# A change to a kernel

A Trainium2 kernel in raw Bass. Each change is traced through the code before it is run; then its result is given, and at the end why.

## The inputs

From the reference program:

~~~python
D_MODEL = 1024
BATCH = 1
SEQ = 256
DEPTH = 2
HEAD_DIM = 64
DIL_PAIRS = ((128, 1), (512, 4), (2048, 16))
N_DIL_GROUPS = len(DIL_PAIRS)
DIL_HEADS_PER_GROUP = 4
DIL_HEADS = N_DIL_GROUPS * DIL_HEADS_PER_GROUP
SB_HEADS = 4
DIL_WIDTH = DIL_HEADS * HEAD_DIM
SB_WIDTH = SB_HEADS * HEAD_DIM
DIL_OUT_WIDTH = DIL_HEADS_PER_GROUP * HEAD_DIM
N_BRANCHES = 2
IN_COLS = 3 * DIL_WIDTH + 3 * SB_WIDTH + N_BRANCHES * D_MODEL
D_FF = 2816
CONV_WIDTH = 3
ROPE_THETA = 500000.0
ROPE_DIM = HEAD_DIM // 4
Q_BLOCK = 128
NORM_EPS = 1e-5
MAX_POS_OFFSET = 4096
MASK_VALUE = -1e30
CHUNK = 64
N_MEM = 256
EPS = 1e-6
NEG_INF = -1e30
H_A = 8
DH_A = 64
D_LAT = 128
H_IDX = 8
DH_IDX = 64
TOPK_MAX = 256
H_B = 4
DH_B = 64
H_C = 16
H_C_KV = 2
G_C = H_C // H_C_KV
DH_C = 64
WINDOW = 128
WIN_CHUNKS = WINDOW // CHUNK
BAND = (WIN_CHUNKS + 1) * CHUNK
H_X = 4
DH_X = 64
D_FF_2 = 4 * D_MODEL
N_BUCKETS = 32
MAX_DIST = 1024
H_BIAS = H_A + H_B + H_C
N_EVEN = (DEPTH + 1) // 2
N_ODD = DEPTH // 2
def setup_inputs(seed=0):
    out = dict(first_inputs(seed))
    for name, value in second_inputs(seed + 1).items():
        if name != "x":
            out[name + "_2"] = value
    return out
def setup_inputs(seed=0):
    import zlib
    import numpy as np
    out = dict(_drawn_inputs(seed))
    spreads = {}
    factors = {'od_sinks_2': 8.0}
    for name, (base, spread) in spreads.items():
        noise = np.random.default_rng([zlib.crc32(name.encode()), seed]).standard_normal(out[name].shape)
        drawn = base * np.exp(spread * noise) if base else spread * noise
        out[name] = __import__('jax').numpy.asarray(drawn.astype(out[name].dtype))
    for name, factor in factors.items():
        out[name] = (out[name] * factor).astype(out[name].dtype)
    return out
~~~

## The kernel

This version passes the check below. Parts that the changes do not touch are left out, as marked.

~~~python
from contextlib import ExitStack
import concourse.bass as bass
import numpy as np
from concourse import mybir
F32 = mybir.dt.float32
F32R = mybir.dt.float32r
BF16 = mybir.dt.bfloat16
I32 = mybir.dt.int32
ALU = mybir.AluOpType
ACT = mybir.ActivationFunctionType
AX = mybir.AxisListType
P = 128
TT = 2
SEQ = TT * P
D = 1024
KD = D // P
DEPTH = 2
HD = 64
DIL = (1, 4, 16)
DIL_WINDOW = (128, 512, 2048)
NG, HG = 3, 4
QKV1 = 3072
GC = 256
# ... lines 24 to 32 left out
HA, HB, HC, HX = 8, 4, 16, 4
# ... lines 34 to 42 left out
NBIAS = HA + HB + HC
# ... lines 44 to 62 left out
M_COLS = 3 * P + 3 * SEQ
BAND_SKEW = 16
# ... lines 65 to 67 left out
def shape_constants():
# ... lines 69 to 73 left out
    q = np.arange(SEQ)
    c[:, C_SBM:C_SBM + SEQ] = BIG * (i[:, None] >= q[None, :])
    c[:, C_SBM + SEQ:C_SBM + SEQ + P] = BIG * (i[:, None] >= i[None, :])
# ... lines 77 to 87 left out
    for qt in range(TT):
        nk = P * (qt + 1)
        for g in range(NG):
            gap = (qt * P + i)[:, None] - np.arange(nk)[None, :]
            ok = (gap >= 0) & (gap <= DIL_WINDOW[g]) & (gap % DIL[g] == 0)
            at = (0, 3 * P)[qt] + g * nk
            m[:, at:at + nk] = BIG * ~ok
# ... lines 95 to 118 left out
def build_network(nc, a, out):
    plan = Plan()
    def rows(w, k0, kc, c0, n):
        return w[k0 * P:(k0 + kc) * P, c0:c0 + n].rearrange("(k p) n -> p k n", p=P)
    def wide(w, c0, n, ks=(0, KD // 2)):
        return [(KD // 2, n, [(0, n, rows(w, k, KD // 2, c0, n))]) for k in ks]
# ... lines 125 to 127 left out
    for l in range(DEPTH):
# ... lines 129 to 134 left out
        for j in range(QKV1 // 512):
            plan.job(("in1", l, j), wide(w, 512 * j, 512))
# ... lines 137 to 146 left out
        for j in range(2):
            plan.job(("out1", l, j), wide(a["w_out"][l], 512 * j, 512))
# ... lines 149 to 167 left out
    for l in range(DEPTH):
        even = l % 2 == 0
        for g in range(4):
            plan.group(("mem", l, g), "split")
        plan.job(("kv", l), wide(a["xa_wkv_2"][l], 0, 512))
        for g in range(4):
            plan.group(("x2", l, g), "split")
        w, cols = (a["ev_w_in_2"][0], EV_COLS) if even else (a["od_w_in_2"][0], OD_COLS)
        for j in IN2_ORDER[l % 2]:
            plan.job(("in2", l, j), wide(w, 512 * j, min(512, cols - 512 * j)))
        for keys in (EVEN_GROUPS if even else ODD_GROUPS).values():
# ... lines 179 to 182 left out
        w = a["ev_w_out_2"][0] if even else a["od_w_out_2"][0]
        for j in range(2):
            plan.job(("out2", l, j), wide(w, 512 * j, 512, O2_CHUNKS[l % 2]))
# ... lines 186 to 188 left out
        plan.job(("wq", l), wide(a["xa_wq_2"][l], 0, 256))
# ... lines 190 to 194 left out
        for b in range(2):
            plan.job(("w1", l, b), wide(a["mlp_w1_2"][l], MB * b, MB))
        for b in range(NMB):
            for g in range(2):
                plan.group(("tm", l, b, g), "split")
            if b + 2 < NMB:
                plan.job(("w1", l, b + 2), wide(a["mlp_w1_2"][l], MB * (b + 2), MB))
# ... lines 202 to 212 left out
    GAIN_ROWS = 18
# ... lines 214 to 219 left out
    with ExitStack() as ctx:
        def sb(name, shape, dt=F32):
            return ctx.enter_context(nc.sbuf_tensor(name, shape, dt))
        def sem(name):
            return ctx.enter_context(nc.semaphore(name))
# ... lines 225 to 229 left out
        ahi = sb("ahi", [P, KD, SEQ], F32R)
        alo = sb("alo", [P, KD, SEQ], F32R)
        mhi = sb("mhi", [P, KD, SEQ], F32R)
        mlo = sb("mlo", [P, KD, SEQ], F32R)
        proj = sb("proj", [P, TT, QKV1])
        region = sb("region", [P, 7296])
        qT = sb("qT", [P, 16, SEQ])
        work = sb("work", [P, 4608])
        o_nat = sb("o_nat", [P, TT, D])
# ... lines 239 to 246 left out
        sel = sb("sel", [P, 3 * P], BF16)
        ident_b = sb("ident_b", [P, P], BF16)
# ... lines 249 to 251 left out
        ps = ctx.enter_context(nc.psum_tensor("ps", [P, 8, 512], F32))
# ... lines 253 to 321 left out
        at_s = sem("at_s")
        at_t = sem("at_t")
        at_e = sem("at_e")
# ... lines 325 to 365 left out
        def unit(qt, slot, w, parts, bias, pv, o_bank, o_col, sel_mask=None):
            return dict(qt=qt, slot=slot, w=w, parts=parts, bias=bias, pv=pv, o_bank=o_bank, o_col=o_col, sel=sel_mask)
        def half(i):
            return 64 * (i % 2)
        def dilated_units():
            us = []
            for qt in range(TT):
                nk = P * (qt + 1)
                for h in range(HG):
                    parts, pv = [], []
                    for g in range(NG):
                        i = g * HG + h
                        b = half(i)
                        parts.append((g * nk, nk, qT[b:b + 64, i // 2, qt * P:qt * P + P], qT[b:b + 64, 6 + i // 2, 0:nk]))
                        pv += [proj[:, s, 1536 + i * HD:1536 + i * HD + HD] for s in range(qt + 1)]
                    at = (0, 3 * P)[qt]
                    us.append(unit(qt, h, 3 * nk, parts, dil_mask[:, at:at + 3 * nk], pv, 6, (qt * HG + h) * HD))
            return us
        def head_unit(qt, q, k, nk_of, bias, v, slot, o, masked):
            nk = nk_of(qt)
            return unit(qt, slot, nk, [(0, nk, q(qt), k(nk))], bias(qt, nk), [v(s) for s in range(nk // P)], *o(qt),
                        sel[:, (0, P)[qt]:(0, P)[qt] + nk] if masked else None)
# ... lines 388 to 391 left out
        def band_of(h):
            return lambda qt, nk: band[:, h, SEQ - nk:SEQ]
        def even_heads():
            hs = []
            for i in range(2 * HB):
                b = half(i)
                hs.append((lambda qt, i=i, b=b: qT[b:b + 64, i // 2, qt * P:qt * P + P],
                           lambda nk, i=i, b=b: qT[b:b + 64, 4 + i // 2, 0:nk], causal, band_of(HA + i // 2),
                           lambda s, i=i: proj[:, s, 2248 + P * (i // 2):2248 + P * (i // 2) + P], i, out_at(P * i), False))
            return hs
        def dsa_heads():
            hs = []
            for i in range(HA):
                b = half(i)
                hs.append((lambda qt, i=i, b=b: qT[b:b + 64, 8 + i // 2, qt * P:qt * P + P],
                           lambda nk, i=i, b=b: qT[b:b + 64, 12 + i // 2, 0:nk], causal, band_of(i),
                           lambda s, i=i: proj[:, s, HD * i:HD * i + HD], 2 * HB + i, out_at(HD * i), True))
# ... lines 409 to 413 left out
                hs.append((lambda qt, i=i, b=b: qT[b:b + 64, i // 2, qt * P:qt * P + P],
                           lambda nk, kv=kv, b=b: qT[b:b + 64, 8 + kv, 0:nk], causal, band_of(i),
                           lambda s, kv=kv: proj[:, s, 1152 + HD * kv:1152 + HD * kv + HD], i, out_at(HD * i), False))
            return hs
        def cross_heads():
            hs = []
            for i in range(HX):
                b = half(i)
                hs.append((lambda qt, i=i, b=b: qT[b:b + 64, i // 2, qt * P:qt * P + P],
                           lambda nk, i=i, b=b: qT[b:b + 64, 2 + i // 2, 0:nk], lambda qt: SEQ, lambda qt, nk: None,
                           lambda s, i=i: kvn[:, s, 256 + HD * i:256 + HD * i + HD], i, out_at(HD * i), False))
            return hs
        stages = []
        for l in range(DEPTH):
            stages.append((("dil", l), dilated_units()))
        for l in range(DEPTH):
            if l % 2 == 0:
# ... lines 431 to 437 stand in the diff
        units_of = {}
        for k, us in stages:
            for d in us:
                d["wide"] = us[-1]["w"] > SEQ
            first_unit[k], units_of[k] = n_units, us
            n_units += len(us)
        def copies(u):
            return u // 2 + 1, (u + 1) // 2
        def wait_copied(eng, u):
            d, s = copies(u)
            if u % 2 == 0:
                eng.wait_ge(at_yd, d)
            else:
                eng.wait_ge(at_ya, s)
        def x_count(what, l=0):
            if what == "mix":
                return 2 * (2 * l + 1)
# ... lines 455 to 468 left out
        def evs_act(l, what, b=None):
            per1 = 2 * (6 + NFB)
            if b is not None:
# ... lines 472 to 481 left out
        for l in range(DEPTH):
            order += [("dsa", l)] if l % 2 == 0 else [("odd a", l), ("odd b", l)]
            order.append(("cross", l))
        o_counts = {k: 2 * (i + 1) for i, k in enumerate(order)}
        rs_count, total = {}, 0
        for k in norms:
            total += 1
            rs_count[k] = total
        def sbk(h):
            return work[:, 3072 + 384 * h:3072 + 384 * (h + 1)]
        def sba(h):
            return work[:, 1536 + 384 * h:1536 + 384 * (h + 1)]
        def sbz(h):
            return work[:, 384 * h:384 * (h + 1)]
        def kdup2(tt, kv):
            return kdup[:, (2 * tt + kv) * P:(2 * tt + kv + 1) * P]
        def lag_of(key):
            return 2 if key[0] == "dil" else 3
        def slots_of(key):
            return 2 if key[0] == "dil" else 4
# ... lines 502 to 507 stand in the diff
            return ps[:, 4 + u % 2, 0:d["w"]]
        def bank_of(key):
            if key[0] == "qk2" and key[2] in (2, 3):
                return {2: 7, 3: 3}[key[2]]
            return 4 + plan.groups[key] % 2
        def group_ready(eng, key):
            eng.wait_ge(pe_grp, plan.groups[key] + 1)
        @block.sync
        def _(sp):
            sp.dma_start(ident, a["cst"][:, C_ID:C_ID + P]).then_inc(ident_in, 16)
            sp.dma_start(x[:], a["x"][0].rearrange("(t p) d -> p t d", p=P)).then_inc(x_in, 16)
            sp.dma_start(gain_rows[0:2, :], a["norm_mix"]).then_inc(gains_in, 16)
            sp.dma_start(gain_rows[2:4, :], a["norm_ffn"]).then_inc(gains_in, 16)
            sp.dma_start(gain_rows[4:16, :], a["norm_g_2"].rearrange("l i d -> (l i) d")).then_inc(gains_in, 16)
            sp.dma_start(gain_rows[16:18, :], a["xa_mem_norm_2"]).then_inc(gains_in, 16)
            for n in range(NCH):
                kc, cols, srcs = plan.chunks[n]
# ... lines 525 to 533 left out
                for c0, w, src in srcs:
                    sp.dma_start(dst[:, :, c0:c0 + w], src).then_inc(landed[n % RAW], 16)
# ... lines 536 to 539 left out
        def _(pool):
# ... lines 541 to 545 left out
            def root(key, n_sums, mean=False, src=None, dst=None):
# ... lines 547 to 553 left out
                src = ss[:, i, 0:TT] if src is None else src
                dst = rstd[:, i, 0:TT] if dst is None else dst
# ... lines 556 to 560 left out
            def band_load(h0, n):
                for i in range(BAND_LOADS):
                    at = BAND_SKEW * i
                    src = bass.AP(band_dram.tensor, h0 * line + P - 1 - at, [[PITCH, BAND_SKEW], [line, n], [1, SEQ]])
                    pool.dma_start(band[at:at + BAND_SKEW, 0:n, :], src).then_inc(band_in, 16)
# ... lines 566 to 578 left out
            band_load(0, HA + HB)
            pool.wait_ge(pe_grp, plan.groups["mix", DEPTH - 1, 3] + 1)
            pool.dma_start(o_nat[:], a["mem_2"][0].rearrange("(t p) d -> p t d", p=P)).then_inc(mem_in, 16)
# ... lines 582 to 592 left out
            pool.dma_start(uv.rearrange("p (h d) -> p h d", h=HA), a["ev_a_w_uv_2"][0].rearrange("h l d -> l h d")).then_inc(small_w_in, 16)
            for l in range(DEPTH):
# ... lines 595 to 598 left out
                if l % 2 == 0:
# ... lines 600 to 605 left out
                    parts = [[o_nat[:, qt, c0:c0 + 512].rearrange("p (h d) -> p h d", d=P) for c0 in (512, 0)] for qt in range(TT)]
                    for qt, (o, t) in enumerate(parts):
# ... lines 608 to 611 left out
                    for o, t in parts:
                        step(nc.gpsimd.tensor_tensor(o, o, subln.unsqueeze(1).to_broadcast([P, HB, P]), ALU.mult))
                    pool.wait_ge(diff_sum, TT * (l // 2 + 1))
                    mean, r = small[:, 2:2 + TT, 0:HB], small[:, 4:4 + TT, 0:HB]
                    keep = (1.0 - LAM_INIT) ** 2
                    step(nc.gpsimd.tensor_scalar(mean, mean, 1.0 / (P * keep), EPS2 / keep, ALU.mult, ALU.add))
                    step(nc.gpsimd.tensor_tensor(r, mean, small[:, 0, 0:TT * HB].rearrange("p (t h) -> p t h", t=TT), ALU.pow))
                    for qt, (o, t) in enumerate(parts):
                        nc.gpsimd.tensor_tensor(o, o, r[:, qt].unsqueeze(2).to_broadcast([P, HB, P]), ALU.mult).then_inc(diff_ready, 1)
                for k, key in enumerate(("y2", "yx", "ym")):
                    if key == "ym" and l + 1 < DEPTH:
                        band_load(HA + HB, HC)
                        pool.dma_start(o_nat[:], a["mem_2"][0].rearrange("(t p) d -> p t d", p=P)).then_inc(mem_in, 16)
# ... lines 625 to 631 left out
        def _(pe):
            def half_chunk(n, h, hi, lo, k0, outs, first, final, stream=None, at=(0, 0)):
                kc, cols, _ = plan.chunks[n]
# ... lines 635 to 641 left out
                for tt in range(TT):
                    rows_ = slice(tt * P, tt * P + P)
                    for k in range(kh):
                        kx = k0 + h * kh + k
                        for c0, w, bank in outs[tt]:
                            o = ps[:, bank, at[tt]:at[tt] + w]
                            nc.tensor.matmul(o, hi[:, kx, rows_], wh[:, k, c0:c0 + w], start=first and h == 0 and k == 0 and (tt == 0 or at[1] == 0),
                                             stop=False)
                        for c0, w, bank in outs[tt]:
                            o = ps[:, bank, at[tt]:at[tt] + w]
                            nc.tensor.matmul(o, hi[:, kx, rows_], wl[:, k, c0:c0 + w], start=False, stop=False)
                        for c0, w, bank in outs[tt]:
                            o = ps[:, bank, at[tt]:at[tt] + w]
                            mm = nc.tensor.matmul(o, lo[:, kx, rows_], wh[:, k, c0:c0 + w], start=False,
                                                  stop=final and h == 1 and k == kh - 1 and (tt == 1 or at[1] == 0))
                    mm.then_inc(pe_out, 1)
# ... lines 658 to 666 left out
            def column_chunk(n, hi, lo, k0, bank, first):
                for c in range(2):
                    for h in range(2):
# ... lines 670 to 673 left out
                        for tt in range(TT):
                            xh, xl = (t[:, k0 + h, tt * P:tt * P + P] for t in (hi, lo))
                            o = ps[:, bank(tt, c), :]
                            nc.tensor.matmul(o, xh, wh, start=first and h == 0, stop=False)
                            nc.tensor.matmul(o, xh, wl, start=False, stop=False)
                            mm = nc.tensor.matmul(o, xl, wh, start=False, stop=h == 1)
                            if c == 1:
                                mm.then_inc(pe_out, 1)
                            elif h == 1:
                                mm.then_inc(cols_out, 1)
# ... lines 684 to 694 left out
            def group_bank(key):
# ... lines 696 to 702 left out
                return ps[:, bank_of(key), :]
            def turn_blocks(key, srcs):
                bank = group_bank(key)
                for j, src in enumerate(srcs):
                    mm = nc.tensor.transpose(bank[:, j * P:j * P + P], src, ident)
                mm.then_inc(pe_grp, 1)
            def stream(tag, l, src, ready, gs=(0, 1, 2, 3)):
                turned, waited = [0], [0]
                def turn_to(i):
                    while turned[0] <= min(i, 3):
                        t = turned[0]
                        if t % 2 == 0:
                            ready(t // 2)
                        g = gs[t]
                        turn_blocks((tag, l, g), [src[:, tt, (2 * g + b) * P:(2 * g + b + 1) * P] for b in range(2) for tt in range(TT)])
                        turned[0] += 1
                def need(i):
                    while waited[0] <= i:
                        turn_to(waited[0] + 1)
                        pe.wait_ge(grp_dve, plan.by_number[plan.groups[tag, l, gs[waited[0]]]][2])
                        waited[0] += 1
                return dict(turn_to=turn_to, need=need, place=gs.index)
            def x_half(n):
                return lambda h: pe.wait_ge(x_ready, n - 1 + h)
# ... lines 727 to 744 stand in the diff
                    back = 1 if wide_units else 2
                    if u >= back:
                        wait_copied(pe, u - back)
                    for b in range(d["w"] // P):
                        at = b * P
                        o = ps[:, 4 + at // 512, at % 512:at % 512 + P] if wide_units else ps[:, 4 + u % 2, at:at + P]
                        mm = nc.tensor.transpose(o, step_of(1536, u, d)[:, at:at + P], ident)
                    mm.then_inc(at_x, 1)
                def values(i):
                    u, d = u0 + i, us[i]
                    wait_copied(pe, u)
                    vw = d["pv"][0].shape[-1]
                    o = ps[:, d["o_bank"], d["o_col"]:d["o_col"] + vw]
                    for b, v in enumerate(d["pv"]):
                        mm = nc.tensor.matmul(o, eT[:, u % 2, b * P:b * P + P], v, start=b == 0, stop=b == len(d["pv"]) - 1)
# ... lines 760 to 766 stand in the diff
                    if lag + 1 <= i:
                        values(i - lag - 1)
                    if each:
                        each(i)
            def memory_stream(l):
                sm = stream("mem", l, o_nat, lambda h: pe.wait_ge(mem_in, 16 * (l + 1)))
                sm["turn_to"](1)
                return sm
            pe.wait_ge(ident_in, 16)
            pe.wait_ge(gains_in, 16 * 4)
            bank = group_bank("gains")
            for k in range(KD):
                mm = nc.tensor.transpose(bank[:, k * GAIN_ROWS:(k + 1) * GAIN_ROWS], gain_rows[:, k * P:k * P + P], ident[0:GAIN_ROWS, 0:GAIN_ROWS])
            mm.then_inc(pe_grp, 1)
            def turn_conv():
                pe.wait_ge(cst_in, 16)
                pe.wait_ge(rows_in, 16 * 3)
                bank = group_bank("conv")
                for k in range(FF1 // P):
                    mm = nc.tensor.transpose(bank[:, k * 8:(k + 1) * 8], conv_rows[:, k * P:k * P + P], ident[0:8, 0:8])
                mm.then_inc(pe_grp, 1)
# ... lines 788 to 790 left out
            for l in range(DEPTH):
                sx = stream("x1", l, x, x_half(x_count("ffn", l - 1)) if l else lambda h: pe.wait_ge(x_in, 16))
                def turn_qk(g):
                    c0 = 2 * P * g if g < 6 else 2304 + 2 * P * (g - 6)
                    turn_blocks(("qk1", l, g), [proj[:, tt, c0 + b * P:c0 + (b + 1) * P] for b in range(2) for tt in range(TT)])
# ... lines 796 to 818 left out
                for h in range(HG):
                    b, blk = half(h), 12 + h // 2
                    z = ps[:, h, 0:384]
                    nc.tensor.matmul(z[:, 0:SEQ], qT[b:b + 64, blk + 2, 0:P], qT[b:b + 64, blk, :], start=True, stop=True)
                    nc.tensor.matmul(z[:, SEQ:384], qT[b:b + 64, blk + 2, P:SEQ], qT[b:b + 64, blk, P:SEQ], start=True, stop=True).then_inc(sb_z, 1)
                for f in (2, 3, 4):
                    gate_half(f)
                for h in range(HG):
                    pe.wait_ge(sb_keep, HG * l + h + 1)
                    keep = sbk(h)
                    c = ps[:, h, 0:384]
                    nc.tensor.matmul(c[:, 0:P], tri, keep[:, 0:P], start=True, stop=True)
                    nc.tensor.matmul(c[:, P:SEQ], tri, keep[:, P:SEQ], start=True, stop=False)
                    nc.tensor.matmul(c[:, P:SEQ], ones, keep[:, SEQ:384], start=False, stop=True)
                    nc.tensor.matmul(c[:, SEQ:384], tri, keep[:, SEQ:384], start=True, stop=True).then_inc(sb_sum, 1)
                gate_half(5)
                for h in range(HG):
# ... lines 836 to 838 left out
                    nc.tensor.matmul(ps[:, 6, h * HD:(h + 1) * HD], att[:, 0:P], v[0], start=True, stop=True)
                    at = (HG + h) * HD
                    nc.tensor.matmul(ps[:, 6, at:at + HD], att[:, P:SEQ], v[0], start=True, stop=False)
                    nc.tensor.matmul(ps[:, 6, at:at + HD], att[:, SEQ:384], v[1], start=False, stop=True).then_inc(sb_o, 1)
                def turn_branch(g):
                    c0 = 512 * ("a", "b").index(g)
                    turn_blocks(("y1", l, g), [o_nat[:, tt, c0 + b * P:c0 + (b + 1) * P] for b in range(2) for tt in range(TT)])
# ... lines 846 to 849 left out
                def between_heads(i):
# ... lines 851 to 853 left out
                    if 0 <= h < 2:
                        if h == 0:
                            pe.wait_ge(at_t, first_unit["dil", l] + len(units_of["dil", l]))
# ... lines 857 to 865 left out
                sx = stream("mix", l, o_nat, lambda h: pe.wait_ge(mixed, 4 * l + 2 * h + 2))
# ... lines 867 to 891 left out
            for l in range(DEPTH):
                even = l % 2 == 0
                sx = stream("x2", l, x, x_half(x_count("final") if l == 0 else x_count("ym", l - 1)))
                wide_job(("kv", l), ahi, alo, [6, 7], stream=sm, before={3: lambda: sx["turn_to"](1)})
                cols = EV_COLS if even else OD_COLS
                order = IN2_ORDER[l % 2]
                def blocks_of(c0):
                    return [proj[:, tt, c0 + b * P:c0 + (b + 1) * P] for b in range(2) for tt in range(TT)]
                def taken(*k):
                    pe.wait_ge(grp_act, plan.by_number[plan.groups[(k[0], l) + k[1:]]][1])
                def even_group(k):
# ... lines 903 to 921 left out
                    elif k[0] == "idx":
# ... lines 923 to 926 left out
                        for i in range(2):
                            h = 4 * (g // 2) + g % 2 + 2 * i
                            b = half(h)
                            mm = nc.tensor.matmul(bank[:, i * SEQ:i * SEQ + nk], qiT[b:b + 64, h // 2, qt * P:qt * P + P],
                                                  kicT[b:b + 64, 0, 0:nk], start=True, stop=True)
                        mm.then_inc(pe_grp, 1)
                    elif k[0] == "ka":
# ... lines 934 to 936 left out
                        for b in range(2):
                            mm = nc.tensor.matmul(bank[:, b * SEQ:(b + 1) * SEQ], ukT[:, 2 * k[1] + b, :], kicT[:, 1, :], start=True, stop=True)
                        mm.then_inc(pe_grp, 1)
# ... lines 940 to 950 left out
                def groups_at(s):
                    for k in (EVEN_GROUPS if even else ODD_GROUPS).get(s, ()):
                        (even_group if even else odd_group)(k)
# ... lines 954 to 961 left out
                for s in range(4 * last + (0 if even else 1)):
# ... lines 963 to 967 left out
                if even:
# ... lines 969 to 971 left out
                    def even_waits(i):
# ... lines 973 to 980 left out
                        if i + 1 == 4 * HB:
                            pe.wait_ge(sel_ready, TT)
                        if i == 4 * HB + lag_of(("even", l)):
                            pe.wait_ge(diff_taken, 2 * TT)
                    attention(("even", l), even_waits)
                else:
# ... lines 987 to 997 left out
                    attention(("odd", l), odd_waits)
                so = stream("o2", l, o_nat, lambda h: pe.wait_ge(diff_ready, TT * (l // 2 + 1)) if even and h == 0 else pe.wait_ge(
                    o_ready, o_counts["dsa" if even else ("odd a", "odd b")[h], l]),
# ... lines 1001 to 1011 left out
                turn_blocks(("ox", l), [o_nat[:, tt, b * P:(b + 1) * P] for b in range(2) for tt in range(TT)])
# ... lines 1013 to 1035 left out
        def _(act):
# ... lines 1037 to 1042 left out
            def split_half(m_last):
                while n_split[0] <= min(m_last, 2 * NCH - 1):
                    m = n_split[0]
                    n, h = divmod(m, 2)
                    kc, cols, _ = plan.chunks[n]
# ... lines 1048 to 1058 left out
            def scaled(key, norm, dst, n, banks, func=ACT.Copy, signal=ev_act):
                act.wait_ge(rstd_ready, rs_count[norm])
                for tt in range(TT):
                    product(key, tt)
                    nc.scalar.activation(dst(tt), ps[:, banks[tt], 0:n], func, scale=rstd[:, NORM[norm], tt:tt + 1]).then_inc(signal, 1)
            def stream_hi(tag, l, hi, row=None, gs=range(4)):
                for g in gs:
                    key = (tag, l, g)
                    group_ready(act, key)
                    bank = ps[:, bank_of(key), :]
                    if row is None:
                        nc.scalar.copy(hi[:, 2 * g:2 * g + 2, :].rearrange("p b n -> p (b n)"), bank).then_inc(grp_act, 1)
                    else:
                        nc.scalar.activation(hi[:, 2 * g, :], bank[:, 0:SEQ], ACT.Copy, scale=gains[:, 2 * g, row:row + 1])
                        nc.scalar.activation(hi[:, 2 * g + 1, :], bank[:, SEQ:512], ACT.Copy,
                                             scale=gains[:, 2 * g + 1, row:row + 1]).then_inc(grp_act, 1)
            def take(key, dst, scale=1.0, cols=512, func=ACT.Copy):
                group_ready(act, key)
                bank = ps[:, bank_of(key), 0:cols]
                nc.scalar.activation(dst, bank, func, scale=scale).then_inc(grp_act, 1)
            def blocks(t, b0, n=2):
                return t[:, b0:b0 + n, :].rearrange("p b n -> p (b n)")
            def attention(key, each=None):
                us, u0 = units_of[key], first_unit[key]
                n, lag, slots = len(us), lag_of(key), slots_of(key)
                for i in range(n + lag):
                    if each:
                        each(i)
                    if i < n:
                        u, d = u0 + i, us[i]
                        act.wait_ge(at_t, u + 1)
# ... lines 1090 to 1094 left out
                    if i >= lag and (u0 + i - lag) % 2 == 1:
                        u, d = u0 + i - lag, us[i - lag]
# ... lines 1097 to 1110 left out
            nc.scalar.copy(ident_b[:], ident)
            take("gains", gains[:].rearrange("p k r -> p (k r)"), cols=KD * GAIN_ROWS)
            act.wait_ge(grp_act, plan.by_number[plan.groups["gains"]][1])
            def take_conv():
                take("conv", conv[:].rearrange("p k r -> p (k r)"), cols=8 * (FF1 // P))
                group_ready(act, "bias")
                nc.scalar.activation(band_rows, ps[0:NBIAS, 4 + plan.groups["bias"] % 2, :], ACT.Copy, scale=-1.0).then_inc(grp_act, 1)
            for l in range(DEPTH):
                m0 = 2 * plan.jobs["in1", l, 0][0]
                for g in range(4):
                    stream_hi("x1", l, ahi, row=gain_row["x1", l], gs=(g,))
                    split_half(m0 + (g if g < 2 else g + 2))
# ... lines 1123 to 1196 left out
            def squares(job, key, l, banks=yb, cs=(0, 1)):
                i = NORM[key, l]
                for c in cs:
                    for tt in range(TT):
                        product(job(c), tt, c)
                        nc.scalar.activation(junk_act[:, 2 * c + tt, :], ps[:, banks(tt, c), :], ACT.Square, scale=D ** -0.5,
                                             accum_out=ss[:, i, 2 * c + tt:2 * c + tt + 1]).then_inc(ss_ready, 1)
            for l in range(DEPTH):
                even = l % 2 == 0
# ... lines 1206 to 1212 left out
                cols = EV_COLS if even else OD_COLS
# ... lines 1214 to 1217 left out
                def even_take(k):
                    key = (k[0], l) + k[1:]
                    if k[0] == "idx":
# ... lines 1221 to 1223 left out
                        t = qt * (HA // 2) + g
                        if t >= 2:
                            act.wait_ge(idx_used, t - 1)
                        src = ps[:, bank_of(key), :].rearrange("p (h n) -> p h n", h=2)[:, :, 0:nk]
# ... lines 1228 to 1231 left out
                    elif k[0] == "ki":
                        take(key, kicT[:, 0, :], cols=SEQ)
                    elif k[0] == "ck":
                        take(key, kicT[:, 1, :], cols=SEQ)
# ... lines 1236 to 1250 left out
                def takes_at(s):
                    for k in (EVEN_GROUPS if even else ODD_GROUPS).get(s, ()):
                        (even_take if even else odd_take)(k)
                for s in range(last + (1 if even else 2)):
# ... lines 1255 to 1259 left out
                def last_product(i):
                    if i == 1 and even:
# ... lines 1262 to 1264 left out
                    if i == 11 and not even:
                        takes_at(99)
                if even:
                    act.wait_ge(lam_arg, 2)
                    nc.scalar.activation(small[:, 7, 0:2], small[:, 6, 0:2], ACT.Exp).then_inc(lam_exp, 1)
                    attention(("even", l), each=last_product)
                else:
                    def sink_share(part):
                        heads = slice(8 * part, 8 * part + 8)
                        for qt in range(TT):
                            act.wait_ge(sink_arg, 2 * part + qt + 1)
                            nc.scalar.activation(small[:, 12 + qt, heads], small[:, 14 + qt, heads], ACT.Exp).then_inc(sink_exp, 1)
# ... lines 1277 to 1280 left out
                    attention(("odd", l), each=odd_between)
# ... lines 1282 to 1339 left out
        def _(dve):
# ... lines 1341 to 1350 left out
            def split_half(m_last):
                while n_split[0] <= min(m_last, 2 * NCH - 1):
                    m = n_split[0]
                    n, h = divmod(m, 2)
                    kc, cols, _ = plan.chunks[n]
# ... lines 1356 to 1364 left out
            def group_bank(key):
                return ps[:, bank_of(key), :]
            def hi_ready(key):
                dve.wait_ge(grp_act, plan.by_number[plan.groups[key]][1])
            def stream_lo(tag, l, hi, lo, row=None, gs=range(4)):
                for g in gs:
# ... lines 1371 to 1373 left out
                    if row is None:
                        nc.vector.tensor_tensor(blocks(lo, 2 * g), bank, blocks(hi, 2 * g).bitcast(F32), ALU.subtract).then_inc(grp_dve, 1)
                    else:
                        for b in range(2):
                            ins = nc.vector.scalar_tensor_tensor(out=lo[:, 2 * g + b, :], in0=bank[:, b * SEQ:(b + 1) * SEQ],
# ... lines 1379 to 1381 left out
            def blocks(t, b0, n=2):
                return t[:, b0:b0 + n, :].rearrange("p b n -> p (b n)")
            def lo_of(key, hi, lo, b0):
                hi_ready(key)
                nc.vector.tensor_tensor(blocks(lo, b0), group_bank(key), blocks(hi, b0).bitcast(F32), ALU.subtract).then_inc(grp_dve, 1)
            n_sq = [0]
            def eps_of(key):
                return EPS1 if key[0] in ("x1", "xf", "final") else EPS2
            def squares(key, src, width, tiles=range(TT), junk=junk):
                i = NORM[key]
                for tt in tiles:
                    if n_sq[0]:
                        dve.wait_ge(ss_ready, n_sq[0])
                    nc.vector.tensor_tensor_reduce(out=junk[:, 0:width], in0=src(tt), in1=src(tt), scale=1.0 / width, scalar=eps_of(key), op0=ALU.mult,
                                                   op1=ALU.add, accum_out=ss[:, i, tt:tt + 1]).then_inc(ss_ready, 1)
                    n_sq[0] += 1
            def attention(key, before=None, each=None):
                us, u0 = units_of[key], first_unit[key]
                wide_units = us[-1]["w"] > SEQ
                n, lag, slots = len(us), lag_of(key), slots_of(key)
                for i in range(n + lag):
                    if before:
                        before(i)
                    if i < n:
                        u, d = u0 + i, us[i]
# ... lines 1407 to 1414 stand in the diff
                                                       scalar=nsink[:, s:s + 1] if key[0] == "odd" else 3e38, op0=ALU.add, op1=ALU.min,
                                                       accum_out=low[:, d["qt"], s:s + 1]).then_inc(at_t, 1)
                    if i >= lag and (u0 + i - lag) % 2 == 0:
                        u, d = u0 + i - lag, us[i - lag]
                        dve.wait_ge(at_x, u + 1)
                        if u >= 2:
                            dve.wait_ge(at_o, u - 1)
                        nc.vector.tensor_copy(eT[:, u % 2, 0:d["w"]], turned(u, d)).then_inc(at_yd, 1)
                    if each:
                        each(i)
            def norm_out(key, first, n, dst, ended, sums=True, outputs=True):
                us, u0 = units_of[key], first_unit[key]
                d = us[first]
                qt, s, bank, col = d["qt"], d["slot"], d["o_bank"], d["o_col"]
                r = rden[:, qt, s:s + n]
                dve.wait_ge(at_o, u0 + ended)
                if sums and key[0] == "odd":
                    link(nc.vector.tensor_tensor(r, den[:, qt, s:s + n], small[:, 12 + qt, s:s + n], ALU.add))
                    link(nc.vector.reciprocal(r, r))
                elif sums:
                    link(nc.vector.reciprocal(r, den[:, qt, s:s + n]))
                if outputs:
                    nc.vector.tensor_tensor(dst, ps[:, bank, col:col + n * HD].rearrange("p (h d) -> p h d", d=HD),
                                            r.unsqueeze(2).to_broadcast([P, n, HD]), ALU.mult).then_inc(o_ready, 1)
            def heads_of(t, tt, c0, n, d=HD):
                return t[:, tt, c0:c0 + n * d].rearrange("p (h d) -> p h d", d=d)
# ... lines 1441 to 1444 left out
            def memory_squares(l):
                dve.wait_ge(mem_in, 16 * (l + 1))
                squares(("mem", l), lambda tt: o_nat[:, tt, :], D, junk=junk2)
# ... lines 1448 to 1451 left out
            zero_bias = relu_i[:, 0, 0:SEQ]
            def angles():
# ... lines 1454 to 1463 left out
                for part in (PI_HI, PI_MID, PI_LO):
                    link(nc.vector.scalar_tensor_tensor(out=ang, in0=turns, scalar=-part, in1=ang, op0=ALU.mult, op1=ALU.add))
# ... lines 1466 to 1475 left out
            for l in range(DEPTH):
                m0 = 2 * plan.jobs["in1", l, 0][0]
                for g in range(4):
                    stream_lo("x1", l, ahi, alo, row=gain_row["x1", l], gs=(g,))
                    split_half(m0 + (g if g < 2 else g + 2))
                for tt in range(TT):
                    squares(("x1", l), lambda tt: x[:, tt, :], D, (tt,), junk2)
                    split_half(m0 + 6 + tt)
# ... lines 1484 to 1492 left out
                def gate_out(c):
                    at = slice(GC * c, GC * (c + 1))
                    for tt in range(TT):
                        dve.wait_ge(pe_out, 4 * plan.jobs["gate", l, c][0] + 4)
                        nc.vector.scalar_tensor_tensor(out=gates[:, tt, at], in0=ps[:, 7, GC * tt:GC * (tt + 1)],
                                                       scalar=rstd[:, NORM["x1", l], tt:tt + 1], in1=gate_bias[:, at],
# ... lines 1499 to 1519 left out
                for h in range(HG):
                    dve.wait_ge(sb_z, HG * l + h + 1)
                    n = mark(nc.vector.tensor_tensor(sbz(h), ps[:, h, 0:384], cst[:, C_SBM:C_SBM + 384], ALU.add))
# ... lines 1523 to 1531 left out
                for h in range(HG):
                    dve.wait_ge(sb_sum, HG * l + h + 1)
                    nc.vector.tensor_tensor(sba(h), ps[:, h, 0:384], sbz(h), ALU.subtract).then_inc(sb_arg, 1)
# ... lines 1535 to 1537 left out
                for tt in range(TT):
                    nc.vector.tensor_copy(o_nat[:, tt, 512:768], ps[:, 6, SEQ * tt:SEQ * (tt + 1)]).then_inc(o_ready, 1)
# ... lines 1540 to 1552 left out
                for qt in range(TT):
                    norm_out(("dil", l), HG * qt, HG, heads_of(o_nat, qt, 0, HG), TT * HG)
                def gate_b(c):
                    for tt in range(TT):
                        product(("pb", l), tt)
                        gt = gates[:, tt, D + 512 * c:D + 512 * c + 512]
                        n = mark(nc.vector.tensor_tensor(gt, ps[:, yb(tt, c), :], gt, ALU.mult))
                    return n
                def gate_a(c, n):
                    for tt in range(TT):
                        product(("pa", l), tt, c)
                        o = o_nat[:, tt, 512 * c:512 * c + 512]
                        n = mark(nc.vector.tensor_tensor(o, ps[:, 4 + 2 * c + tt, :], gates[:, tt, 512 * c:512 * c + 512], ALU.mult))
                    after(n)
                    for tt in range(TT):
                        o = o_nat[:, tt, 512 * c:512 * c + 512]
# ... lines 1569 to 1581 left out
                def add_out(j):
                    for tt in range(TT):
                        product(("out1", l, j), tt)
                        xs = x[:, tt, 512 * j:512 * j + 512]
                        ins = nc.vector.tensor_tensor(xs, xs, ps[:, yb(tt, j), :], ALU.add)
# ... lines 1587 to 1600 left out
                for b in range(NFB):
# ... lines 1602 to 1606 left out
                    for f in range(2):
                        w = [conv[:, 2 * b + f, i:i + 1] for i in (3 * l, 3 * l + 1, 3 * l + 2, 6 + l)]
                        n = mark(nc.vector.tensor_scalar(cv[:, f * SEQ:(f + 1) * SEQ], bank[:, f * SEQ:(f + 1) * SEQ], w[2], w[3], ALU.mult, ALU.add))
                    for lag in (1, 2):
                        after(n)
                        for f in range(2):
                            w = conv[:, 2 * b + f, 3 * l + 2 - lag:3 * l + 3 - lag]
                            o = cv[:, f * SEQ + lag:(f + 1) * SEQ]
                            ins = nc.vector.scalar_tensor_tensor(out=o, in0=bank[:, f * SEQ:(f + 1) * SEQ - lag], scalar=w, in1=o,
# ... lines 1616 to 1637 left out
                for c in range(2):
                    for tt in range(TT):
                        product(("down", l, NFB - 1), tt, c)
                        xs = x[:, tt, 512 * c:512 * c + 512]
                        ins = nc.vector.tensor_tensor(xs, xs, ps[:, yb(tt, c), :], ALU.add)
# ... lines 1643 to 1660 left out
            def add_normed(key, l, jobs, mid=None, banks=yb, before_second=None):
# ... lines 1662 to 1664 left out
                def gain(c, tt):
# ... lines 1666 to 1668 left out
                    return mark(nc.vector.tensor_tensor(ystep[:, tt, cs], ps[:, banks(tt, c), :], gain_b[:, cs], ALU.mult))
# ... lines 1670 to 1692 left out
            for l in range(DEPTH):
                even = l % 2 == 0
# ... lines 1695 to 1708 left out
                nc.vector.memset(band[0:64, 0:(HA + HB) if even else HC, 192:256], BIG)
                if not even:
# ... lines 1711 to 1731 left out
                def index_sum(qt, g):
                    nk = causal(qt)
                    adm = cst[:, C_ADM + SEQ - nk:C_ADM + SEQ]
                    t = qt * (HA // 2) + g
                    dve.wait_ge(grp_act, plan.by_number[plan.groups["idx", l, qt, g]][1])
                    for i in range(2):
                        h = 4 * (g // 2) + g % 2 + 2 * i
                        ins = nc.vector.scalar_tensor_tensor(out=cand[qt][:, 0:nk], in0=relu_i[:, t % 2, i * SEQ:i * SEQ + nk],
# ... lines 1740 to 1746 left out
                def top_rounds(qt, r0, r1):
# ... lines 1748 to 1753 left out
                    if r1 == TOPK // 8:
                        nc.vector.tensor_scalar(sel[:, (0, P)[qt]:(0, P)[qt] + nk], c, SENTINEL / 2, BIG, ALU.is_gt, ALU.mult).then_inc(sel_ready, 1)
# ... lines 1756 to 1793 left out
                for s in range(last + (1 if even else 2)):
                    split_half(n0 + min(s + 3, last + 3))
                    (even_step if even else odd_step)(s)
                split_half(n0 + last + 3)
                if even:
                    nlam = small[:, 7, 2:3]
                    def diff_out(qt, k, m):
                        o = heads_of(o_nat, qt, 512, HB, P)
                        t = heads_of(o_nat, qt, 0, HB, P)
# ... lines 1803 to 1809 left out
                        y = ps[:, (6, 2)[qt] + k, :].rearrange("p (h m d) -> p h m d", m=2, d=P)[:, :, m, :]
                        nc.vector.tensor_tensor((o, t)[m][:, hs], y, r.unsqueeze(2).to_broadcast([P, 2, P]), ALU.mult).then_inc(diff_taken, 1)
                    def even_between(i):
                        if i == 0:
                            dve.wait_ge(lam_exp, 1)
                            link(nc.vector.tensor_tensor(nlam, small[:, 7, 1:2], small[:, 7, 0:1], ALU.subtract))
                            link(nc.vector.tensor_scalar(nlam, nlam, -LAM_INIT, None, ALU.add))
                        if 1 <= i <= 6:
                            top_rounds(1, 1 + i, 2 + i)
                        for part in range(2):
                            step = i - 8 * part - DIFF_OUT
                            if 0 <= step < 2 * TT:
                                dve.wait_ge(at_o, first_unit["even", l] + 8 * (part + 1))
                                diff_out(step // 2, part, step % 2)
                        if i in DIFF_SUMS:
                            qt = DIFF_SUMS.index(i)
                            dve.wait_ge(diff_sq, TT * (l // 2) + qt + 1)
                            nc.vector.tensor_reduce(small[:, 2 + qt, 0:HB], heads_of(o_nat, qt, 0, HB, P), AX.X, ALU.add).then_inc(diff_sum, 1)
# ... lines 1828 to 1834 stand in the diff
                        for qt in range(TT):
                            nc.vector.tensor_tensor(small[:, 14 + qt, heads], low[:, qt, heads], nsink[:, heads], ALU.subtract).then_inc(sink_arg, 1)
                    def odd_between(i):
                        if i == 10:
                            qk2_take(2)
                        if i == 16:
                            sink_args(0)
                        if i == 20:
                            dve.wait_ge(sink_exp, TT)
                            for qt in range(TT):
                                odd_norm(qt, 0, outputs=False)
                        if i in ODD_NORMS:
                            odd_norm(ODD_NORMS.index(i), 0, sums=False)
                        if i == 32:
                            sink_args(1)
                    attention(("odd", l), each=odd_between)
                g0, g1, g2, g3 = O2_GROUPS[l % 2]
                n0 = 2 * plan.jobs["out2", l, 0][0]
                split_half(n0)
                stream_lo("o2", l, ahi, alo, gs=(g0,))
                split_half(n0 + 1)
                if not even:
                    dve.wait_ge(sink_exp, 2 * TT)
                if even:
# ... lines 1859 to 1865 stand in the diff
                n0 = 2 * plan.jobs["out2", l, 0][0]
                split_half(n0 + 2)
                stream_lo("o2", l, ahi, alo, gs=(g2,))
                split_half(n0 + 4)
                stream_lo("o2", l, ahi, alo, gs=(g3,))
                split_half(n0 + 7)
                def before_second():
                    key = ("qkx", l, 0)
                    group_ready(dve, key)
                    nc.vector.tensor_copy(blocks(qT, 2), group_bank(key)).then_inc(grp_dve, 1)
                    nc.vector.memset(zero_bias, 0.0)
                    split_half(n0 + 9)
                add_normed("y2", l, [("out2", l, 0), ("out2", l, 1)], None, y2b, before_second)
                split_half(n0 + 10)
                stream_lo("xx", l, mhi, mlo, row=gain_row["xx", l], gs=(0, 1))
                split_half(n0 + 11)
                squares(("xx", l), lambda tt: x[:, tt, :], D)
                stream_lo("xx", l, mhi, mlo, row=gain_row["xx", l], gs=(2, 3))
                def cross_between(i):
                    if i == HX + lag_of(("cross", l)) + 1:
                        norm_out(("cross", l), 0, HX, heads_of(o_nat, 0, 0, HX), HX)
                split_half(n0 + 13)
                attention(("cross", l), cross_between)
                norm_out(("cross", l), HX, HX, heads_of(o_nat, 1, 0, HX), TT * HX)
# ... lines 1890 to 1937 left out
def kernel(**inputs):
# ... lines 1939 to 1947 left out
    out = nc.dram_tensor("out", (1, SEQ, D), mybir.dt.float32, kind="ExternalOutput").ap()
# ... lines 1949 to 1951 left out
~~~

## The check

Each version is built for the chip and then run in the instruction-level simulator with its race detector on. The run must end, and the outputs must be finite and agree with the reference within bounds. A version can fail by a data race, a semaphore race, a deadlock, NaN or inf, wrong values, a read of memory that it has not written, or a refusal by the build. The simulator fills memory that was never written with NaN and refuses most reads of bytes that still belong to an earlier tile.

## Change 1, to the kernel above

~~~diff
--- before.py
+++ after.py
@@ -431,7 +431,7 @@
                 heads = even_heads() + dsa_heads()
             else:
                 heads = odd_heads()
-            us = [head_unit(qt, *h) for h in heads for qt in range(TT)]
+            us = [head_unit(qt, *h) for j in range(0, len(heads), 2) for qt in range(TT) for h in heads[j:j + 2]]
             stages.append((("even" if l % 2 == 0 else "odd", l), us))
             stages.append((("cross", l), [head_unit(qt, *h) for qt in range(TT) for h in cross_heads()]))
         first_unit, n_units = {}, 0
@@ -502,6 +502,11 @@
         def step_of(first, u, d):
             at = first + (768 * (u % 2) if d["wide"] else SEQ * (u % 4))
             return work[:, at:at + d["w"]]
+        def scores_of(u, d):
+            if d["wide"]:
+                return ps[:, 2 * (u % 2):2 * (u % 2) + 2, :].rearrange("p b n -> p (b n)")[:, 0:d["w"]]
+            at = SEQ * (u // 2 % 2)
+            return ps[:, u % 2, at:at + d["w"]]
         def turned(u, d):
             if d["w"] > SEQ or d["wide"]:
                 return ps[:, 4:6, :].rearrange("p b n -> p (b n)")[:, 0:d["w"]]
@@ -727,18 +732,18 @@
             def attention(key, each=None):
                 us, u0 = units_of[key], first_unit[key]
                 wide_units = us[-1]["w"] > SEQ
-                def s_bank(u):
-                    return 2 * (u % 2) if wide_units else u % 2
                 def scores(i):
-                    u, d = u0 + i, us[i]
-                    if u >= 2:
-                        pe.wait_ge(at_t, u - 1)
-                    flat = ps[:, s_bank(u):s_bank(u) + (2 if wide_units else 1), :].rearrange("p b n -> p (b n)")
-                    for c0, n, q, k in d["parts"]:
-                        mm = nc.tensor.matmul(flat[:, c0:c0 + n], q, k, start=True, stop=d["sel"] is None)
-                    if d["sel"] is not None:
-                        mm = nc.tensor.matmul(flat[:, 0:d["w"]], ident_b[:], d["sel"], start=False, stop=True)
-                    mm.then_inc(at_s, 1)
+                    pair = [(u0 + i + j, us[i + j]) for j in range(2)]
+                    back = 2 if wide_units else 4
+                    if u0 + i >= back:
+                        pe.wait_ge(at_t, u0 + i + 2 - back)
+                    for (c0, n, q, k), (c1, _, q1, k1) in zip(pair[0][1]["parts"], pair[1][1]["parts"]):
+                        m0 = nc.tensor.matmul(scores_of(*pair[0])[:, c0:c0 + n], q, k, start=True, stop=pair[0][1]["sel"] is None)
+                        m1 = nc.tensor.matmul(scores_of(*pair[1])[:, c1:c1 + n], q1, k1, start=True, stop=pair[1][1]["sel"] is None)
+                    if pair[0][1]["sel"] is not None:
+                        m0, m1 = [nc.tensor.matmul(scores_of(u, d), ident_b[:], d["sel"], start=False, stop=True) for u, d in pair]
+                    m0.then_inc(at_s, 1)
+                    m1.then_inc(at_s, 1)
                 def turn(i):
                     u, d = u0 + i, us[i]
                     pe.wait_ge(at_e, u + 1)
@@ -760,7 +765,7 @@
                     mm.then_inc(at_o, 1)
                 n, lag = len(us), lag_of(key)
                 for i in range(n + lag + 1):
-                    if i < n:
+                    if i < n and i % 2 == 0:
                         scores(i)
                     if lag <= i < n + lag:
                         turn(i - lag)
@@ -1407,8 +1412,7 @@
                         dve.wait_ge(at_s, u + 1)
                         if u >= slots:
                             dve.wait_ge(at_e, u - slots + 1)
-                        b0 = 2 * (u % 2) if wide_units else u % 2
-                        flat = ps[:, b0:b0 + (2 if wide_units else 1), :].rearrange("p b n -> p (b n)")[:, 0:d["w"]]
+                        flat = scores_of(u, d)
                         s = d["slot"]
                         bias = zero_bias if d["bias"] is None else d["bias"]
                         nc.vector.tensor_tensor_reduce(out=step_of(0, u, d), in0=flat, in1=bias, scale=1.0,
@@ -1828,7 +1832,7 @@
                     attention(("even", l), each=even_between)
                 else:
                     def odd_norm(qt, part, sums=True, outputs=True):
-                        norm_out(("odd", l), 16 * part + qt, 8, heads_of(o_nat, qt, 512 * part, 8), 16 * (part + 1), sums, outputs)
+                        norm_out(("odd", l), 16 * part + 2 * qt, 8, heads_of(o_nat, qt, 512 * part, 8), 16 * (part + 1), sums, outputs)
                     def sink_args(part):
                         heads = slice(8 * part, 8 * part + 8)
                         dve.wait_ge(at_t, first_unit["odd", l] + 16 * (part + 1))
@@ -1859,7 +1863,7 @@
                     dve.wait_ge(diff_ready, TT * (l // 2 + 1))
                 for qt in range(TT):
                     if even:
-                        norm_out(("even", l), 4 * HB + qt, HA, heads_of(o_nat, qt, 0, HA), 4 * HB + 2 * HA)
+                        norm_out(("even", l), 4 * HB + 2 * qt, HA, heads_of(o_nat, qt, 0, HA), 4 * HB + 2 * HA)
                     else:
                         odd_norm(qt, 1)
                 stream_lo("o2", l, ahi, alo, gs=(g1,))
~~~

### Trace

1. Hunks in order.
 - Hunk 1: the order of `us` for the even and odd stages becomes head pairs inside each `qt`.
 - Hunk 2: a new `scores_of(u, d)`. Wide units take two banks at `2 * (u % 2)`; narrow units take bank `u % 2` at column 0 or 256 by `u // 2 % 2`.
 - Hunk 3: TensorE `scores` issues two units per call, with a new `at_t` wait and two `at_s` increments.
 - Hunk 4: `scores` is called at even `i` only.
 - Hunk 5: VectorE reads `scores_of(u, d)`.
 - Hunks 6 and 7: the `first` index of `norm_out` becomes `+ 2 * qt`.

2. Hunk 1. For `j` = 0 the units are (qt0,h0), (qt0,h1), (qt1,h0), (qt1,h1). The even stage has 8 + 8 heads, so 32 units; the odd stage has 16 heads, so 32. Does a pair ever mix head kinds or `qt`? Pairs start at even heads and the even/dsa boundary is at head 8, so both members share `qt`, `nk` and the presence of `sel`. Both widths in `zip` agree.

3. Is the global unit number even at each pair start? Dilated stages have 8 units each, so 16; the even stage starts at 16, the first cross at 48, odd at 56, the second cross at 88. All are even, so pair members land in banks 0 and 1, or in 0-1 and 2-3 when wide.

4. Row tiles. Heads `i` and `i + 1` use `half` 0 and 64, so the two matmuls can overlap in the array. The Trainium skill's PSUM page says different row tiles must not write one bank at once. `m0` goes to bank 0 and `m1` to bank 1, so within a pair that closes. For wide parts at columns 0, 256 and 512, part parity follows `h`, since `i = g * HG + h`; each unit keeps one row half and its own two banks.

5. Accumulation bits. For a dsa pair the order is start in bank 0, start in bank 1, then `ident_b` with `start=False` in each. No other start in the same bank comes between. A start into the other half of a bank clears bits but not data, and the earlier unit's group has ended. Values survive.

6. Wide slots. `back` = 2 and the wait is `at_t >= u0 + i`: for units 2 and 3 it is 2, so units 0 and 1 have been read before their banks are overwritten. The first pair at `u0 = 0` needs no earlier score read. The last pair of the first stage, 6 and 7, waits for 6. Closed.

7. Narrow slots. `back` = 4 and the wait is `at_t >= u0 + i - 2`. Trips in the even stage, `u0 = 16`:
 - i = 0: units 16, 17; `u // 2 % 2` = 0; columns 0 up, banks 0 and 1; wait 14.
 - i = 2: units 18, 19; columns 256 up, banks 0 and 1; wait 16.
 - i = 4: units 20, 21; columns 0 up, banks 0 and 1; wait 18, so units 16 and 17 are read.
 - i = 30: units 46, 47; wait 44.
Bytes are never overwritten early: units 20 and 21 reuse the columns of 16 and 17, and those reads are complete.

8. Does TensorE write a bank that VectorE is still reading? At i = 2 the wait for 16 is satisfied by the dilated units alone. VectorE's `tensor_tensor_reduce` of unit 16 reads bank 0, columns 0 to 127; TensorE's matmul for unit 18 writes bank 0, columns 256 up. The output spans 128 partitions, and so does the read: same bank, same quadrants.

9. Can another wait order them? Between `scores(0)` and `scores(2)`, trips 0 and 1 run no `turn`, because lag is 3 and `turn` needs `lag <= i`; `values` starts at i = 4. `turn` would wait `at_e`, but it is not reached. Hooks in `even_waits` at small `i` are partly left out, so a middle trip is tested. At i = 10 (units 26, 27) the wait is `at_t >= 24`, so units through 23 are read. Trip 9 ran `turn(6)`, unit 22, with `at_e >= 23`, and `values(5)`, unit 21. Nothing requires unit 25's score read, which is in bank 1. VectorE may read unit 25 in bank 1 while unit 27 is written there.

10. The removed wait was `at_t >= u - 1` with one bank per parity: unit 26 waited for 25, meaning unit 24 was read. The change drops exactly that wait. The cross stage has the same gap: units 50 and 51 wait only for 48, while unit 48's read of bank 0 needs `at_t` 49.

11. Does distinct column range excuse it? The PSUM page states that TensorE writes against VectorE reads in one bank and quadrant collide even at disjoint columns, and hardware does not arbitrate. The suspicion stands.

12. Deadlock. `scores(i)` needs VectorE through trip i - 3, whose copy concerns unit i - 6 at latest; TensorE has turned up to i - 4. In wide stages, `at_t` of unit i - 1 needs the copy of unit i - 4 at most, and unit i - 3 is already turned. `sel_ready` is waited in `each(15)`, before `scores(16)`, the first dsa pair. No cycle in the printed lines.

13. `norm_out`. Even: `us[16]` is dsa head 0 at qt0, `us[18]` at qt1. Odd: 16·part + 2·qt likewise. Slot, bank and column match, and the ended counts 16 and 32 cover all those units. `diff_out` at 8·(part + 1) covers four even heads in both `qt`. Values agree.

14. Ranking: arithmetic, indices and progress hold. The narrow stages leave TensorE writes and VectorE reads of one bank unordered, starting at units 16 and 18 unless a left-out hook intervenes, and recurring through the stages. The forecast is a PSUM bank conflict reported as a race.

Verdict before the run: it fails with a data race (chance of passing: 13 in 100).

### Result

The version failed with a data race.

~~~text
PsumBankConflict: PSUM bank conflict (core 0): PE WRITE(ps) and the earlier DVE READ(ps) both use PSUM bank 1, partitions 0-31, and nothing orders them: the earlier instruction is DVE instruction #781 and engine PE is only synchronized with DVE instructions through #778.
Prior Instruction I-13055 : DVE TENSOR_TENSOR_REDUCE_ADD_MIN wait:S[at_e]>=14 out=[dt.float32@work_set+256:[[4608, 128], [1, 128]], dt.float32@low_set+1:[[32, 128], [1, 1]]] in=[dt.float32@ps_set+512:[[4096, 128], [1, 128]], dt.float32@region_set+2176:[[7296, 128], [1, 128]], 300000000000000000000000000000000000000, 1] isa_opcode=174 verify=True op_name=TENSOR_TENSOR_REDUCE_ADD_MIN rd1_en=True subdim=0 shape=CustomDveShape.TTSS imm2=0.0 row=2 perf_max=0 stateful=False 
Current Instruction I-5783 :  PE Matmult out=[dt.float32@ps_set+768:[[4096, 128], [1, 256]]] in=[dt.float32@qT_set+263168:[[4096, 64], [1, 256]], dt.float32@qT_set+262272:[[4096, 64], [1, 128]]] start_tensor_calc=True stop_tensor_calc=True tile_size=(64, 128) tile_position=(64, 0)  update:S[at_s]++1
~~~

## Trying a fix

Steps 8 and 10 found this fault. DVE #781 carries `at_e` >= 14, hence unit 17, reading bank 1 from +512. PE's write at +768, tile (64, 0), is unit 19. Its wait, `at_t` >= 16, reaches only #778, unit 15. With both banks used by each pair, every pair must await all earlier score reads.

~~~diff
--- before.py
+++ after.py
@@ -735,7 +735,6 @@
                 def scores(i):
                     pair = [(u0 + i + j, us[i + j]) for j in range(2)]
-                    back = 2 if wide_units else 4
-                    if u0 + i >= back:
-                        pe.wait_ge(at_t, u0 + i + 2 - back)
+                    if u0 + i > 0:
+                        pe.wait_ge(at_t, u0 + i)
                     for (c0, n, q, k), (c1, _, q1, k1) in zip(pair[0][1]["parts"], pair[1][1]["parts"]):
                         m0 = nc.tensor.matmul(scores_of(*pair[0])[:, c0:c0 + n], q, k, start=True, stop=pair[0][1]["sel"] is None)
~~~

Units 18 and 19 now wait for 18 counts, so the reads of 16 and 17 precede them; the same holds in every narrow stage. Wide waits are unchanged. VectorE can reduce unit i - 1 with turns through i - 4 already issued. The new risk is a deadlock: the hook at trip 10, `qk2_take(2)`, likely needs a TensorE group issued before `scores(12)`, and those lines are left out. The printed `at_o` waits fit, so passing is expected. Chance of passing: 86 in 100.

The patched version passed the check.

The pass confirms that waiting for all earlier score reads cures the fault and builds no deadlock in the simulator; the patched version was not run on a chip. The patch gives up the overlap of one pair's matmuls with the previous pair's reads. `SEQ * (u // 2 % 2)` stays but no longer buys it. "#778, unit 15" was wrong: unit 15 is the last dilated unit, and much VectorE work stands between it and the even stage. In the printed code only the two `nlam` instructions of `even_between(0)` stand between the reductions of units 16 and 17, so #778 is no earlier than unit 16's reduction. The wait for 16 counts does reach only unit 15; what brought TensorE as far as #778 is not in the printed lines, and it still stops short of unit 17's read. "The printed `at_o` waits fit" was partly a guess: the values of `DIFF_OUT` and `ODD_NORMS` are left out.

## Why change 1 failed

The rule works by PSUM bank and quadrant, not by bytes. The Trainium skill's PSUM page says that a TensorE write and a VectorE read in one bank and quadrant at the same time raise `PSUM_COLLISION` even at disjoint columns, unarbitrated. Before the change, each unit's wait for `u - 1` covered the last read of its own bank. A chip would be harmed whenever the two overlap in time; not run.

The trace in hindsight. The forecast was right. Steps 7, 8 and 11 decided it: the wait of 16 for the pair 18 and 19, one bank for two column halves, and the rule that disjoint columns still collide.

Step 8 worked the bank 0 pair, 16 and 18; the message names bank 1, under the same wait. As #778 is no earlier than unit 16's reduction, the write of unit 18 was ordered after the read of 16, though not by the wait in `scores`; the first unordered pair reported is 17 and 19. Step 9 rested partly on the left-out lines of `even_waits`, and step 14 rightly kept that reservation for 16 and 18. The cross-stage gap of step 10 was not reached by the failing run; the patched version lacks it, since units 50 and 51 wait for 50. The pass supports steps 2 and 13 in the simulator, and step 12's finding of no deadlock under an even stricter wait.

To carry over. When score slots are doubled inside a PSUM bank and the wait is relaxed to match, check that every TensorE write is still ordered after the earlier VectorE reads of the same bank in the quadrants it writes, not only of the columns it reuses.
